# A change to a kernel

A Trainium2 kernel in raw Bass. Each change is traced through the code before it is run; then its result is given, and at the end why.

## The inputs

From the reference program:

~~~python
D_MODEL = 1024
BATCH = 1
SEQ = 512
DEPTH = 1
CHUNK = 64
HEAD_DIM = 64
SB_HEADS = 8
FOX_HEADS = 8
SB_WIDTH = SB_HEADS * HEAD_DIM
FOX_WIDTH = FOX_HEADS * HEAD_DIM
MIX_WIDTH = SB_WIDTH + FOX_WIDTH
FFN_HIDDEN = 2816
Q_BLOCK = 128
N_SUBLAYERS = 3
EPS = 1e-6
IN_COLS = 3 * SB_WIDTH + 4 * FOX_WIDTH + FOX_HEADS
kernel_name = 'hybrid_stickbreak_forgetting_macaron_block'
_drawn_inputs = setup_inputs
def setup_inputs(seed: int = 0) -> dict:
    key = jax.random.key(seed)
    ks = jax.random.split(key, 24)
    f32 = jnp.float32
    def nrm(k, shape, s):
        return jax.random.normal(k, shape, f32) * s
    def gain(k, shape):
        return 1.0 + 0.05 * jax.random.normal(k, shape, f32)
    d = D_MODEL
    return {
        'x': jax.random.normal(ks[0], (BATCH, SEQ, d), f32),
        'c': jax.random.normal(ks[1], (BATCH, d), f32),
        'w_ada': nrm(ks[2], (DEPTH, d, 3 * N_SUBLAYERS * d), 0.5 * d ** -0.5),
        'b_ada': nrm(ks[3], (DEPTH, 3 * N_SUBLAYERS * d), 0.02),
        'g_ffn1': gain(ks[4], (DEPTH, d)),
        'w_ffn1_up': nrm(ks[5], (DEPTH, d, 2 * FFN_HIDDEN), d ** -0.5),
        'w_ffn1_down': nrm(ks[6], (DEPTH, FFN_HIDDEN, d), FFN_HIDDEN ** -0.5),
        'g_mix': gain(ks[7], (DEPTH, d)),
        'w_in': nrm(ks[8], (DEPTH, d, IN_COLS), d ** -0.5),
        'b_forget': 2.0 + 0.5 * jax.random.normal(ks[9], (DEPTH, FOX_HEADS), f32),
        'g_fox_q': gain(ks[10], (DEPTH, HEAD_DIM)),
        'g_fox_k': gain(ks[11], (DEPTH, HEAD_DIM)),
        'g_sb_out': gain(ks[12], (DEPTH, SB_WIDTH)),
        'g_fox_out': gain(ks[13], (DEPTH, FOX_WIDTH)),
        'w_out': nrm(ks[14], (DEPTH, MIX_WIDTH, d), MIX_WIDTH ** -0.5),
        'g_ffn2': gain(ks[15], (DEPTH, d)),
        'w_ffn2_up': nrm(ks[16], (DEPTH, d, 2 * FFN_HIDDEN), d ** -0.5),
        'w_ffn2_down': nrm(ks[17], (DEPTH, FFN_HIDDEN, d), FFN_HIDDEN ** -0.5),
        'g_final': gain(ks[18], (d,)),
    }
def setup_inputs(seed=0):
    import zlib
    import numpy as np
    out = dict(_drawn_inputs(seed))
    spreads = {}
    factors = {'g_ffn1': 7.599,
     'g_mix': 3.992,
     'g_fox_q': 8.0,
     'g_fox_k': 8.0,
     'g_sb_out': 27.889,
     'g_fox_out': 42.478,
     'g_ffn2': 7.903}
    for name, (base, spread) in spreads.items():
        noise = np.random.default_rng([zlib.crc32(name.encode()), seed]).standard_normal(out[name].shape)
        drawn = base * np.exp(spread * noise) if base else spread * noise
        out[name] = __import__('jax').numpy.asarray(drawn.astype(out[name].dtype))
    for name, factor in factors.items():
        out[name] = (out[name] * factor).astype(out[name].dtype)
    return out
~~~

## The kernel

This version passes the check below. Parts that the changes do not touch are left out, as marked.

~~~python
from contextlib import ExitStack
import concourse.bass as bass
from concourse import mybir
ALU = mybir.AluOpType
ACT = mybir.ActivationFunctionType
F32 = mybir.dt.float32
F32R = mybir.dt.float32r
BF16 = mybir.dt.bfloat16
AX_X = mybir.AxisListType.X
EXP_LN_SET = "natural_log_exp_and_others"
P = 128
SEQ = 512
TB = SEQ // P
D = 1024
KC = D // P
FFN = 2816
FC = FFN // P
HD = 64
JOBS = 8
SBJ = 4
EPS = 1e-6
N_IDENT, N_CONSTS = 4, 15
NEG = -(2.0 ** 126)
WS = 1024
DOWN_PARTS = ((0, 8), (8, 8), (16, 6))
# ... lines 26 to 32 stand in the diff
T_DOWN1 = T_UP1 + 2 * FC
T_MIX = T_DOWN1 + 3 * KC
# ... lines 35 to 39 left out
RAW = 4
SPLIT = 2
# ... lines 42 to 105 left out
        c, part, half = queue[0]
# ... lines 107 to 153 left out
        before = units[p - 1] if p else None
# ... lines 155 to 214 left out
):
    ctx = ExitStack()
    with ctx:
        def sem(name):
            return ctx.enter_context(nc.semaphore(name))
# ... lines 220 to 226 left out
        def at(name, shape, dt, offset):
            return nc.alloc_sbuf_tensor_at(name, shape, dt, offset=slab_base + offset)
        def keep(name, shape, dt=F32):
            t = at(name, shape, dt, top[0])
            top[0] += size(shape, dt)
            return t
        slab_base = nc.sbuf_base - 207 * 1024
        xT = keep("xT", [P, KC, SEQ])
        w_raw = keep("w_raw", [P, RAW, WS])
        w_hi = keep("w_hi", [P, SPLIT, WS], F32R)
        w_lo = keep("w_lo", [P, SPLIT, WS], F32R)
        ident = keep("ident", [P, P])
        ident_bf = keep("ident_bf", [P, P], BF16)
# ... lines 240 to 242 left out
        ones = keep("ones", [P, 1])
        rowsel_f = keep("rowsel_f", [HD, JOBS])
        rowsel = keep("rowsel", [HD, JOBS], F32R)
        vcol = keep("vcol", [P, P])
# ... lines 247 to 253 stand in the diff
        small = keep("small", [P, 32])
        tmp_offset = top[0]
        tmp_a = keep("tmp_a", [P, 2, SEQ])
        tmp_b = keep("tmp_b", [P, 2, SEQ])
        tmp = at("tmp", [P, 4, SEQ], F32, tmp_offset)
        ssum = keep("ssum", [P, SEQ])
        rstd = keep("rstd", [P, SEQ])
        h_offset = top[0]
        h_hi = keep("h_hi", [P, KC, SEQ], F32R)
        h_lo = keep("h_lo", [P, KC, SEQ], F32R)
        region = top[0]
        hid_hi = at("hid_hi", [P, FC, SEQ], F32R, region)
# ... lines 266 to 279 stand in the diff
        v_hi = keep("v_hi", [P, 2, 2 * TB, 3, HD], F32R)
        v_lo = keep("v_lo", [P, 2, 2 * TB, 3, HD], F32R)
# ... lines 282 to 298 left out
        wf_lo = at("wf_lo", [P, KC * JOBS + P], F32R, beyond + 3 * SEQ * 4 + 1024)
        wf_raw = at("wf_raw", [P, KC, JOBS], F32, beyond + 3 * SEQ * 4 + 2048)
        assert top[0] <= 207 * 1024
# ... lines 302 to 318 stand in the diff
        w_hi_done, w_lo_done, w_used = sem("w_hi_done"), sem("w_lo_done"), sem("w_used")
        vec_turned, vec_cols = sem("vec_turned"), sem("vec_cols")
        cond_ready = sem("cond_ready")
# ... lines 322 to 328 stand in the diff
        mix_zero = sem("mix_zero")
        wf_split, wf_split_hi, f_logit, f_act, f_dve = (
            sem("wf_split"), sem("wf_split_hi"), sem("f_logit"), sem("f_act"), sem("f_dve"))
        chunk_hi, qk_ready, v_ready = (
            sem("chunk_hi"), sem("qk_ready"), sem("v_ready"))
        g_copy, g_exp, g_ln, g_ready = sem("g_copy"), sem("g_exp"), sem("g_ln"), sem("g_ready")
        s_done, relu_done, abs_done, eneg_done, e_ready, scan_done, d_ready, p_ready_sb = (
            sem("s_done"), sem("relu_done"), sem("abs_done"), sem("eneg_done"), sem("e_ready"),
# ... lines 337 to 350 left out
        up_v = [w.rearrange("o (k p) n -> (o p) k n", p=P) for w in (w_ffn1_up, w_ffn2_up)]
# ... lines 352 to 354 left out
        ada_v = w_ada.rearrange("o (k p) n -> (o p) k n", p=P)
        def col(row, n=1):
            return vcol[:, row:row + n]
        R_BADA, R_G = 0, (NADA, NADA + KC, NADA + 2 * KC)
        R_GO = NADA + 3 * KC
        R_C = R_GO + JOBS
        R_GQ, R_GK = R_C + KC, R_C + KC + 1
        def tile8(buf, slot, k=KC):
            return buf[:, slot, 0:WS].rearrange("p (k n) -> p k n", k=KC)[:, 0:k, :]
# ... lines 364 to 372 left out
            return [(0, slice(1, 5, 3), slice(0, 2)), (1, slice(1, 5, 3), slice(2, 4))]
# ... lines 374 to 380 stand in the diff
            what, n, _, _ = CHUNKS[ci]
# ... lines 382 to 401 left out
        block = ctx.enter_context(nc.Block())
# ... lines 403 to 443 left out
        def _(sp):
            def load_w(t, slot, dst, src):
                sp.wait_ge(w_lo_done, t - RAW + 1)
                sp.dma_start(dst, src).then_inc(w_in_sem[slot], 16)
            def load_up(ffn, base, f, j):
                for half in range(2):
# ... lines 450 to 484 stand in the diff
                for j in range(4):
# ... lines 486 to 491 left out
            for kind, n, _, tile in CHUNKS:
                if kind == "v":
                    c0 = (2 if n < 2 else 5) * 512 + (n % 2) * 256
# ... lines 495 to 497 left out
                else:
                    c0 = (3 * 512 if n >= SBJ else 0) + (n % SBJ) * P + {"q": 0, "k": 512, "g": 3 * 512}[kind]
# ... lines 500 to 520 left out
        def _(pe):
            mm = nc.tensor.matmul
            def three(dst, wh, wl, xh, xl, start, stop, skip=False):
                mm(dst, wh, xh, start=start, stop=False, skip_group_check=skip)
                mm(dst, wh, xl, start=False, stop=False, skip_group_check=skip)
                return mm(dst, wl, xh, start=False, stop=stop, skip_group_check=skip)
            def split_ready(t):
# ... lines 528 to 578 stand in the diff
                    split_ready(base + n)
                return three(bank[2 * (n % 2) + n // 2][:], tile8(hi, n % 2)[:, k, :], tile8(lo, n % 2)[:, k, :],
                             h_hi[:, k, :], h_lo[:, k, :], k == 0, k == KC - 1)
            def first_tiles(base, k, hi2, lo2):
                for n in range(4):
                    last = tile_chunk(base, n, k, hi2, lo2)
# ... lines 585 to 635 stand in the diff
                    n = 4 * i + j
                    pe.wait_ge(x_upd, n + KC - 1)
                    for part, (k0, nk) in enumerate(DOWN_PARTS):
                        t = T_DOWN1 + 3 * j + part
                        split_ready(12 * i + t)
                        if part == 2:
                            pe.wait_ge(hid_done, FC)
                        for k in range(nk):
                            last = three(bank[j % 2][:], tile8(w_hi, t % 2)[:, k, :], tile8(w_lo, t % 2)[:, k, :],
                                         hid_hi[:, k0 + k, :], hid_lo[:, k0 + k, :],
# ... lines 646 to 654 stand in the diff
                             h_hi[:, k, :], h_lo[:, k, :],
# ... lines 656 to 659 left out
            for step in STEPS:
# ... lines 661 to 722 left out
                elif kind == "turn":
# ... lines 724 to 730 left out
                        pe.wait_ge(pt_ready, unit - 1)
# ... lines 732 to 738 stand in the diff
                    last.then_inc(t_done, 1)
# ... lines 740 to 823 left out
        def _(act):
            a = nc.scalar.activation
            def split_hi(t, slot=None, raw=None, used=None):
# ... lines 827 to 836 left out
                else:
                    act.wait_ge(w_used, t - SPLIT + 1)
                a(w_hi[:, s, :], w_raw[:, r, :], ACT.Copy).then_inc(w_hi_done, 1)
            nc.scalar.preload_act_table_set(EXP_LN_SET)
            act.wait_ge(vec_zero, 1)
            for src, row, rows in ((c, R_C, KC), (b_ada, R_BADA, NADA), (g_ffn1, R_G[0], KC), (g_mix, R_G[1], KC),
                                   (g_ffn2, R_G[2], KC), (g_sb_out, R_GO, SBJ), (g_fox_out, R_GO + SBJ, SBJ)):
                act.dma_start(vecs[row:row + rows, :], src.rearrange("o (r p) -> (o r) p", p=P)).then_inc(vec_in, 16)
# ... lines 845 to 865 stand in the diff
                act.wait_ge(xn_done, n + 1)
                a(h_hi[:, k, :], tmp[:, k % 4, :], ACT.Identity,
                  bias=ada[:, 3 * KC * s + k:3 * KC * s + k + 1]).then_inc(h_hi_done, 1)
# ... lines 869 to 872 left out
                        split_first(T_UP2 + 3, w3_hi)
# ... lines 874 to 910 stand in the diff
                    split_hi(t + SPLIT, half, (2 * j + half + SPLIT) % RAW)
                    if half == 0:
                        a(tmp_a[:, j, :], bank[j][:], ACT.Silu).then_inc(silu_done, 1)
                hidden_high(f, j, hid0)
            def hidden_high(f, j, hid0):
# ... lines 916 to 929 stand in the diff
            with act.Fori(1, FC // 2) as i:
# ... lines 931 to 933 left out
            with act.Fori(0, 2) as i:
                for j in range(4):
                    for part in range(3):
                        t = T_DOWN1 + 3 * j + part
# ... lines 938 to 944 stand in the diff
            f_z, f_e = ssum[0:JOBS, :], nrm[0:JOBS, :]
# ... lines 946 to 1075 left out
            for n in range(KC):
                if n < 2:
                    split_hi(n + T_OUT + 4, used=n + T_OUT)
# ... lines 1079 to 1085 stand in the diff
            make_rstd(2)
            for h in range(2):
                act.wait_ge(row_done, h + 1)
                a(gate_row[:, 0, h * 512:(h + 1) * 512], bank[6 + h][:], ACT.Copy).then_inc(row_copied, 1)
# ... lines 1090 to 1125 left out
        def _(dve):
            v = nc.vector
            def split_lo(t, slot=None, raw=None):
# ... lines 1129 to 1131 left out
                v.tensor_tensor(w_lo[:, s, :], w_raw[:, r, :], w_hi[:, s, :].bitcast(F32), ALU.subtract)\
                    .then_inc(w_lo_done, 1)
            v.memset(vecs[:], 0.0).then_inc(vec_zero, 1)
            for buf in (wf_hi, wf_lo):
                v.memset(buf[:].bitcast(F32), 0.0).then_inc(wf_zero, 1)
            def ada_product(k, source, products):
                if k == 0:
                    ins = v.tensor_scalar(ada_acc[:], source, cond[:, 0:1], None, ALU.mult)
                else:
# ... lines 1141 to 1158 stand in the diff
            def x_normed(s, k):
                n = KC * s + k
                if k >= 4:
                    dve.wait_ge(h_done, n - 3)
                v.scalar_tensor_tensor(tmp[:, k % 4, :], xT[:, k, :], amp[:, k:k + 1], rstd[:], ALU.mult, ALU.mult)\
                    .then_inc(xn_done, 1)
            def h_low(n):
                s, k = divmod(n, KC)
                dve.wait_ge(h_hi_done, n + 1)
                v.scalar_tensor_tensor(h_lo[:, k, :], tmp[:, k % 4, :], ada[:, 3 * KC * s + k:3 * KC * s + k + 1],
                                       h_hi[:, k, :].bitcast(F32), ALU.add, ALU.subtract).then_inc(h_done, 1)
            def split_first_lo(t, hi, lo):
                dve.wait_ge(w_hi_done, t + 1)
                v.tensor_tensor(lo[:, t % SPLIT, :], w_raw[:, t % RAW, :], hi[:, t % SPLIT, :].bitcast(F32),
# ... lines 1173 to 1179 stand in the diff
                        h_low(KC * s + k - 1)
# ... lines 1181 to 1273 stand in the diff
            def hidden(base, f, j, hid0, first=False):
                dve.wait_ge(silu_done, hid0 + f + 1)
                dve.wait_ge(w_used, base + 2 * f + 2)
                if not first:
                    dve.wait_ge(hid_done, hid0 + f - 1)
                v.tensor_tensor(tmp_b[:, j, :], tmp_a[:, j, :], bank[2 + j][:], ALU.mult).then_inc(hid_f32, 1)
            with dve.Fori(0, UP_BLOCKS) as i:
                for q in range(4):
                    f, j = 4 * i + 2 + q, q % 2
                    for half in range(2):
                        block_product(i + B_LOOP, 2 * q + half)
# ... lines 1285 to 1291 stand in the diff
                    dve.wait_ge(scan_done, 5 * SBJ)
                v.memset(tmp_a[:, 1, :], 0.0).then_inc(sq_zero, 1)
# ... lines 1294 to 1301 stand in the diff
            v.tensor_copy(wf_hi[:, 0:KC * JOBS], wf_raw[:].rearrange("p k n -> p (k n)")).then_inc(wf_split_hi, 1)
            dve.wait_ge(wf_split_hi, 1)
            v.tensor_tensor(wf_lo[:, 0:KC * JOBS], wf_raw[:].rearrange("p k n -> p (k n)"),
# ... lines 1305 to 1311 stand in the diff
            with dve.Fori(0, 2) as i:
                for j in range(4):
                    n = 4 * i + j
                    for part in range(3):
                        t = T_DOWN1 + 3 * j + part
                        if part == 0:
                            add_squares(1, n, j)
# ... lines 1319 to 1325 stand in the diff
                                           gate[:, bass.ds(n, 1)], xT[:, bass.ds(n, 1), :], ALU.mult, ALU.add)\
                        .then_inc(x_upd, 1)
# ... lines 1328 to 1534 left out
~~~

## The check

Each version is built for the chip and then run in the instruction-level simulator with its race detector on. The run must end, and the outputs must be finite and agree with the reference within bounds. A version can fail by a data race, a semaphore race, a deadlock, NaN or inf, wrong values, a read of memory that it has not written, or a refusal by the build. The simulator fills memory that was never written with NaN and refuses most reads of bytes that still belong to an earlier tile.

## Change 1, to the kernel above

~~~diff
--- before.py
+++ after.py
@@ -26,7 +26,10 @@
 NAT_PARTS = ((0, 2), (2, 2), (4, 1), (5, 1)) + tuple((k, 2) for k in range(6, 22, 2))
 NADA = 9 * KC
 NBLOCK = 9
-B_SHIFT, B_SCALE, B_LOOP = 0, 1, 2
+B_LOOP = 2
+XR_BANK = (0, 1, 2, 3, 1, 3, 1, 3)
+PIECES = ((1, 0), (0, 0), (1, 1), (0, 1))
+SCALE_A, SHIFT_A, SCALE_B, SHIFT_B = range(4)
 UP_BLOCKS = (FC - 2) // 4
 DOWN_CHUNKS = (3, 3, 2, 0)
 T_UP1 = 0
@@ -247,7 +250,6 @@
         ada = keep("ada", [P, NADA])
         amp = keep("amp", [P, KC])
         gate = keep("gate", [P, KC])
-        first_bias = keep("first_bias", [P, 4])
         cond = keep("cond", [P, KC])
         gq8 = keep("gq8", [P, 1])
         b_f = keep("b_f", [JOBS, 1])
@@ -266,14 +268,13 @@
         hid_lo = at("hid_lo", [P, FC, SEQ], F32R, region + FC * SEQ * 4)
         ada_w = at("ada_w", [P, 2, D], F32, region + 2 * FC * SEQ * 4)
         ada_acc = at("ada_acc", [P, D], F32, region + 2 * FC * SEQ * 4 + 2 * D * 4)
-        x_nat = at("x_nat", [P, TB, D], F32, region)
-        xr = at("xr", [P, KC, SEQ], F32, region)
+        xr_nat = at("xr_nat", [P, TB, D], F32, region)
+        x_nat = at("x_nat", [P, TB, D], F32, region + TB * D * 4)
+        xr = at("xr", [P, KC, SEQ], F32, region + TB * D * 4)
         vecs = at("vecs", [P, P], F32, region + 109056)
-        ada_first = at("ada_first", [P, 2, KC, D], F32, region + TB * D * 4)
-        w2_hi = at("w2_hi", [P, SPLIT, WS], F32R, region + TB * D * 4 + 2 * KC * D * 4)
-        w2_lo = at("w2_lo", [P, SPLIT, WS], F32R, region + TB * D * 4 + 2 * KC * D * 4 + SPLIT * WS * 4)
-        w_first = [at(f"w_first{n}", [P, 1, WS], F32, region + (102400, 109568)[n]) for n in range(2)]
-        assert 102400 >= 2 * FC * SEQ * 4 + 3 * D * 4
+        ada_first = at("ada_first", [P, 4, KC, SEQ], F32, region + 2 * TB * D * 4)
+        w2_hi = at("w2_hi", [P, SPLIT, WS], F32R, region)
+        w2_lo = at("w2_lo", [P, SPLIT, WS], F32R, region + SPLIT * WS * 4)
         y = at("y", [P, TB, D], F32, h_offset)
         gfin_row = at("gfin_row", [P, D], F32, h_offset + TB * D * 4)
         top[0] = region
@@ -302,17 +303,15 @@
         assert region + 2 * FC * SEQ * 4 + 3 * D * 4 <= beyond + 3 * SEQ * 4
         bank = [ctx.enter_context(nc.psum_tensor(f"bank{i}", [P, SEQ], F32)) for i in range(8)]
         wf_zero = sem("wf_zero")
-        scale_in = [sem(f"scale_in{k}") for k in range(KC)]
-        shift_in = [sem(f"shift_in{k}") for k in range(KC)]
-        amp_done, xr_done, raw_hi, raw_done, first_used = (
-            sem("amp_done"), sem("xr_done"), sem("raw_hi"), sem("raw_done"), sem("first_used"))
-        bias_summed, bias_col = sem("bias_summed"), sem("bias_col")
+        piece_in = [[sem(f"piece{p}_in{n}") for n in range(KC // 2)] for p in range(4)]
+        nat_sq, nat_ln, nat_rstd, xr_scaled = sem("nat_sq"), sem("nat_ln"), sem("nat_rstd"), sem("xr_scaled")
+        xr_turned, xr_ready = sem("xr_turned"), sem("xr_ready")
+        ada_red, amp_done = sem("ada_red"), sem("amp_done")
         rowsel_done, sq_zero = sem("rowsel_done"), sem("sq_zero")
         cond_e, cond_1, cond_r = sem("cond_e"), sem("cond_1"), sem("cond_r")
         vec_zero, vec_in, fbias_in, wf_in = sem("vec_zero"), sem("vec_in"), sem("fbias_in"), sem("wf_in")
-        x_in = [sem("x_in0"), sem("x_in1")]
+        x_in = [sem(f"x_in{tb}") for tb in range(TB)]
         w_in_sem = [sem(f"w_loaded{i}") for i in range(RAW)]
-        w_first_in = [sem("w_first_in0"), sem("w_first_in1")]
         ada_in = [sem("ada_loaded0"), sem("ada_loaded1")]
         gfin_in = sem("gfin_in")
         consts = sem("consts")
@@ -322,7 +321,7 @@
         x_turned = sem("x_turned")
         x_upd, sq_done, sq_added = sem("x_upd"), sem("sq_done"), sem("sq_added")
         sum_done, ln_done, rstd_done = sem("sum_done"), sem("ln_done"), sem("rstd_done")
-        xn_done, h_full, h_hi_done, h_done = sem("xn_done"), sem("h_full"), sem("h_hi_done"), sem("h_done")
+        xn_done, h_hi_done, h_done = sem("xn_done"), sem("h_hi_done"), sem("h_done")
         ada_mul, ada_col, ada_out, coef = sem("ada_mul"), sem("ada_col"), sem("ada_out"), sem("coef")
         silu_done, hid_f32, hid_hi_done, hid_done = (
             sem("silu_done"), sem("hid_f32"), sem("hid_hi_done"), sem("hid_done"))
@@ -374,7 +373,7 @@
         def blocks(b, which):
             return b[:].rearrange("p (b n) -> p b n", n=P)[:, which, :]
         def landed(t, r):
-            return 4 * t + 16 - 4 * r - (16 if r < 2 else 0)
+            return 4 * t + 16 - 4 * r
         def norm_of(what, j):
             return [n for n, e in enumerate(NORMS) if e[0:2] == (what, j)][0]
         def chunk_read(ci):
@@ -450,35 +449,32 @@
                     load_w(base + 2 * f + half, 2 * j + half, tile8(w_raw, 2 * j + half),
                            up_v[ffn][:, :, bass.ds(f * P + half * FFN, P)])
             def load_up_first(n):
-                dst, landing = (tile8(w_first[n], 0), w_first_in[n]) if n < 2 else (tile8(w_raw, n), w_in_sem[n])
                 c0 = n // 2 * P + n % 2 * FFN
-                sp.dma_start(dst, up_v[0][:, :, c0:c0 + P]).then_inc(landing, 16)
+                sp.dma_start(tile8(w_raw, n), up_v[0][:, :, c0:c0 + P]).then_inc(w_in_sem[n], 16)
             def load_ada(block, k):
-                sp.wait_ge(ada_mul, KC * block + k - 1 - KC)
+                sp.wait_ge(ada_mul, KC * block + k - 1)
                 sp.dma_start(ada_w[:, k % 2, :], ada_v[:, k, bass.ds(block * D, D)]).then_inc(ada_in[k % 2], 16)
-            def load_first_block(block, half, landed):
-                for k in range(KC):
-                    sp.dma_start(ada_first[:, half, k, :], ada_v[:, k, block * D:(block + 1) * D])\
-                      .then_inc(landed[k], 16)
-            def load_x(half):
-                sp.dma_start(x_nat[:, :, half * 512:(half + 1) * 512],
-                             x.rearrange("o (t p) d -> (o p) t d", p=P)[:, :, half * 512:(half + 1) * 512])\
-                  .then_inc(x_in[half], 16)
-            load_x(0)
-            load_x(1)
-            load_first_block(B_SCALE, 0, scale_in)
+            def load_piece(p):
+                block, half = PIECES[p]
+                c0 = block * D + half * SEQ
+                for n in range(KC // 2):
+                    sp.dma_start(ada_first[:, p, 2 * n:2 * n + 2, :], ada_v[:, 2 * n:2 * n + 2, c0:c0 + SEQ])\
+                      .then_inc(piece_in[p][n], 16)
+            for tb in range(TB):
+                sp.dma_start(x_nat[:, tb, :], x[0, tb * P:(tb + 1) * P, :]).then_inc(x_in[tb], 16)
+            load_piece(SCALE_A)
+            load_piece(SHIFT_A)
             for n in range(4):
                 load_up_first(n)
-            load_first_block(B_SHIFT, 1, shift_in)
+            load_piece(SCALE_B)
+            load_piece(SHIFT_B)
             sp.dma_start(b_f[:], b_forget.rearrange("o h -> h o")).then_inc(fbias_in, 16)
             sp.dma_start(wf_raw[:], in_v[:, :, 7 * 512:7 * 512 + JOBS]).then_inc(wf_in, 16)
+            sp.wait_ge(ada_mul, 2 * KC)
             with sp.Fori(0, UP_BLOCKS) as i:
                 for q in range(4):
-                    if q == 1:
-                        sp.wait_ge(bias_summed, 2)
                     load_up(0, T_UP1, 4 * i + 2 + q, q % 2)
                     if q % 2:
-                        sp.wait_ge(w_used, 4)
                         for k in range(2 * q - 2, 2 * q + 2):
                             load_ada(i + B_LOOP, k)
             with sp.Fori(0, 2) as i:
@@ -528,51 +524,78 @@
                 pe.wait_ge(w_lo_done, t + 1)
             def sum_squares(s):
                 b = bank[3 if s == 2 else 6]
-                pe.wait_ge(sq_added, (KC + 1) * s + KC - 1)
+                pe.wait_ge(sq_added, (KC + 1) * s)
                 mm(b[:], ones[:, 0:1].broadcast_to([P, P]), ssum[:], start=True, stop=False)
-                pe.wait_ge(sq_done, KC * (s + 1))
+                pe.wait_ge(sq_done, KC * s)
                 mm(b[:], ones[:, 0:1].broadcast_to([P, P]), tmp_a[:, 1, :], start=False, stop=True)\
                     .then_inc(sum_done, 1)
-            def ada_direct(block, k, landed):
-                pe.wait_ge(landed[k], 16)
-                for j in range(KC):
-                    last = mm(bank[4][:, j:j + 1], ada_first[:, 1 - block, k, j * P:(j + 1) * P], cond[:, k:k + 1],
+            def scale_columns(p, k):
+                if k % 2 == 0:
+                    pe.wait_ge(piece_in[p][k // 2], 16)
+                for j in range(4):
+                    last = mm(bank[4 + p // 2][:, j:j + 1], ada_first[:, p, k, j * P:(j + 1) * P], cond[:, k:k + 1],
                               start=k == 0 and j == 0, stop=k == KC - 1, skip_group_check=True)
                 if k == KC - 1:
                     last.then_inc(ada_col, 1)
-            def ada_columns(products, read):
+            def shift_columns(p):
+                pe.wait_ge(ada_mul, KC * (p // 2 + 1))
+                for j in range(4):
+                    last = mm(bank[6 + p // 2][:, j:j + 1], ada_acc[:, p // 2 * SEQ + j * P:p // 2 * SEQ + (j + 1) * P],
+                              ones[:], start=True, stop=True)
+                last.then_inc(ada_col, 1)
+            def ada_turn(products, read):
                 pe.wait_ge(ada_mul, products)
                 pe.wait_ge(ada_out, read)
                 for j in range(KC):
-                    last = mm(bank[4][:, j:j + 1], ada_acc[:, j * P:(j + 1) * P], ones[:], start=True, stop=True)
+                    last = nc.tensor.transpose(bank[4 + j // 4][:, j % 4 * P:(j % 4 + 1) * P],
+                                               ada_acc[:, j * P:(j + 1) * P], ident[:])
                 last.then_inc(ada_col, 1)
             def warm(n):
                 for _ in range(n):
-                    mm(bank[3][:].rearrange("p (b n) -> p b n", n=P), ident_bf[:],
+                    mm(bank[5][:].rearrange("p (b n) -> p b n", n=P), ident_bf[:],
                        ident_bf[:].rearrange("p (o n) -> p o n", o=1).broadcast_to([P, 4, P]), start=True, stop=True)
+            def turn_x(k):
+                if k >= 4:
+                    pe.wait_ge(x_upd, k - 3)
+                for tb in range(TB):
+                    if k == 0:
+                        pe.wait_ge(x_in[tb], 16)
+                    last = nc.tensor.transpose(bank[k % 4][:, tb * P:(tb + 1) * P],
+                                               x_nat[:, tb, k * P:(k + 1) * P], ident[:])
+                last.then_inc(x_turned, 1)
+            def turn_xr(k):
+                if k < 4:
+                    pe.wait_ge(x_upd, k + 5)
+                else:
+                    pe.wait_ge(xr_ready, k - 3)
+                for tb in range(TB):
+                    if k == 0:
+                        pe.wait_ge(xr_scaled, tb + 1)
+                    last = nc.tensor.transpose(bank[XR_BANK[k]][:, tb * P:(tb + 1) * P],
+                                               xr_nat[:, tb, k * P:(k + 1) * P], ident[:])
+                last.then_inc(xr_turned, 1)
             pe.wait_ge(consts, N_IDENT)
-            for k in range(KC):
-                if k % 4 == 0:
-                    pe.wait_ge(x_in[k // 4], 16)
-                if k >= 2:
-                    pe.wait_ge(sq_done, k - 1)
-                for t in range(TB):
-                    last = nc.tensor.transpose(bank[k % 2][:, t * P:(t + 1) * P],
-                                               x_nat[:, t, k * P:(k + 1) * P], ident[:])
-                last.then_inc(x_turned, 1)
-                if k == 1:
-                    pe.wait_ge(vec_in, 16 * 11)
-                    nc.tensor.transpose(bank[7][:, 0:P], vecs[:], ident[:]).then_inc(vec_turned, 1)
-                if k == 2:
-                    pe.wait_ge(consts, N_CONSTS)
-                    pe.wait_ge(cond_ready, 1)
-                if k >= 3:
-                    ada_direct(B_SCALE, k - 3, scale_in)
-            sum_squares(0)
-            for k in range(KC - 3, KC):
-                ada_direct(B_SCALE, k, scale_in)
-                warm(2)
-            warm(10)
+            warm(12)
+            for k in range(3):
+                turn_x(k)
+            pe.wait_ge(vec_in, 16 * 11)
+            nc.tensor.transpose(bank[7][:, 0:P], vecs[:], ident[:]).then_inc(vec_turned, 1)
+            warm(2)
+            turn_x(3)
+            pe.wait_ge(cond_ready, 1)
+            for k in range(4, KC):
+                scale_columns(SCALE_A, k - 4)
+                warm(1)
+                turn_x(k)
+            for k in range(4, KC):
+                scale_columns(SCALE_A, k)
+                warm(1)
+                turn_xr(k - 4)
+            pe.wait_ge(consts, N_CONSTS)
+            shift_columns(SHIFT_A)
+            for k in range(4, 6):
+                turn_xr(k)
+            warm(4)
             def tile_chunk(base, n, k, hi2, lo2):
                 hi, lo = (w_hi, w_lo) if n < SPLIT else (hi2, lo2)
                 if k == 0:
@@ -585,51 +608,38 @@
                     if k == KC - 1:
                         last.then_inc(w_used, 1)
             def first_pair(f, k):
-                pe.wait_ge(raw_done, k + 1)
+                pe.wait_ge(h_done, k + 1)
                 for n in (2 * f, 2 * f + 1):
                     last = tile_chunk(T_UP1, n, k, w2_hi, w2_lo)
                     if k == KC - 1:
                         last.then_inc(w_used, 1)
-                    elif f == 1 and n == 3:
-                        last.then_inc(first_used, 1)
-            def shift_bias(f):
-                for n in (2 * f, 2 * f + 1):
-                    for k in range(KC):
-                        raw = tile8(w_first[n], 0) if n < 2 else tile8(w_raw, n)
-                        last = mm(bank[6 + f][:, n:n + 1], raw[:, k, :], ada[:, k:k + 1], start=n % 2 == 0 and k == 0,
-                                  stop=k == KC - 1, skip_group_check=True)
-                last.then_inc(bias_summed, 1)
-            for n in range(2):
-                for k in range(3):
-                    pe.wait_ge(raw_done, k + 1)
-                    tile_chunk(T_UP1, n, k, w2_hi, w2_lo)
-            for k in range(3):
+            for k in range(4):
+                first_pair(0, k)
+                if k < 2:
+                    turn_xr(6 + k)
+            for k in range(4):
+                if k == 0:
+                    pe.wait_ge(xr_ready, KC)
                 first_pair(1, k)
-            for k in range(3, KC):
+                scale_columns(SCALE_B, 2 * k)
+                scale_columns(SCALE_B, 2 * k + 1)
+            shift_columns(SHIFT_B)
+            for k in range(4, KC):
                 first_pair(0, k)
-            for k in range(3, KC):
                 first_pair(1, k)
-                if k == 4:
-                    ada_columns(KC, B_SCALE)
-                if k > 5:
-                    if k == 6:
-                        pe.wait_ge(ada_out, 2)
-                    shift_bias(k - 6)
-            def up_pair(base, f, j, hid0, fresh=False):
+            def up_pair(base, f, j, hid0):
                 for half in range(2):
                     split_ready(base + 2 * f + half)
                     if half == 0:
                         pe.wait_ge(hid_f32, hid0 + f - 1)
                     for k in range(KC):
-                        if fresh and half == 0:
-                            pe.wait_ge(h_done, k + 1)
                         last = three(bank[2 * half + j][:], tile8(w_hi, half)[:, k, :], tile8(w_lo, half)[:, k, :],
                                      h_hi[:, k, :], h_lo[:, k, :], k == 0, k == KC - 1)
                     last.then_inc(w_used, 1)
             with pe.Fori(0, UP_BLOCKS) as i:
                 for q in range(4):
-                    up_pair(T_UP1, 4 * i + 2 + q, q % 2, 0, q == 0)
-                ada_columns(KC * i + 2 * KC, i + B_LOOP)
+                    up_pair(T_UP1, 4 * i + 2 + q, q % 2, 0)
+                ada_turn(KC * i + 3 * KC, i + 4)
             pe.wait_ge(hid_done, FC - 1)
             with pe.Fori(0, 2) as i:
                 for j in range(4):
@@ -646,9 +656,10 @@
                                          part == 0 and k == 0, k0 + k == FC - 1)
                         last.then_inc(w_used, 1)
                         if j == 3 and part == 0:
-                            ada_columns(KC * i + (UP_BLOCKS + 2) * KC, i + B_LOOP + UP_BLOCKS)
+                            ada_turn(KC * i + (UP_BLOCKS + 3) * KC, i + 4 + UP_BLOCKS)
             sum_squares(1)
             pe.wait_ge(wf_split, 1)
+            pe.wait_ge(ada_out, NBLOCK + 2)
             for k in range(KC):
                 pe.wait_ge(h_done, KC + k + 1)
                 last = three(bank[5][:], wf_hi[:, k * JOBS:k * JOBS + P], wf_lo[:, k * JOBS:k * JOBS + P],
@@ -732,7 +743,7 @@
                     elif unit == 1:
                         pe.wait_ge(f_act, 1)
                     else:
-                        pe.wait_ge(ada_out, NBLOCK)
+                        pe.wait_ge(ada_out, NBLOCK + 2)
                     for b in range(4):
                         last = nc.tensor.transpose(bank[4 + unit % 2][:, b * P:(b + 1) * P],
                                                    tmp_b[:, unit % 2, b * P:(b + 1) * P], ident[:])
@@ -845,21 +856,32 @@
             for src, row in ((g_fox_q, R_GQ), (g_fox_k, R_GK)):
                 for h in range(2):
                     act.dma_start(vecs[row:row + 1, h * HD:(h + 1) * HD], src).then_inc(vec_in, 16)
-            for k in range(KC):
+            def square_nat(tb):
+                act.wait_ge(x_in[tb], 16)
+                a((tmp_a if tb % 2 == 0 else tmp_b)[:].rearrange("p b n -> p (b n)"), x_nat[:, tb, :], ACT.Square,
+                  accum_out=small[:, 16 + tb:17 + tb]).then_inc(nat_sq, 1)
+            def keep_x(k):
                 act.wait_ge(x_turned, k + 1)
-                a(xT[:, k, :], bank[k % 2][:], ACT.Copy).then_inc(x_upd, 1)
-                if k >= 2:
-                    act.wait_ge(sq_added, k - 1)
-                a(tmp_a[:, k % 2, :], bank[k % 2][:], ACT.Square).then_inc(sq_done, 1)
-                if k == 1:
-                    act.wait_ge(vec_turned, 1)
-                    a(vcol[:], bank[7][:, 0:P], ACT.Copy).then_inc(vec_cols, 1)
-                    act.wait_ge(vec_cols, 1)
-                    a(cond[:], col(R_C, KC), ACT.Exp, scale=-1.0).then_inc(cond_e, 1)
+                a(xT[:, k, :], bank[k % 4][:], ACT.Copy).then_inc(x_upd, 1)
+            for tb in range(TB):
+                if tb >= 2:
+                    act.wait_ge(nat_sq, tb - 1)
+                square_nat(tb)
+            act.wait_ge(nat_sq, TB)
+            a(small[:, 20:24], small[:, 16:20], ACT.Ln, bias=EPS, scale=1.0 / D).then_inc(nat_ln, 1)
+            act.wait_ge(nat_ln, 1)
+            a(small[:, 20:24], small[:, 20:24], ACT.Exp, scale=-0.5).then_inc(nat_rstd, 1)
+            keep_x(0)
+            act.wait_ge(vec_turned, 1)
+            a(vcol[:], bank[7][:, 0:P], ACT.Copy).then_inc(vec_cols, 1)
+            act.wait_ge(vec_cols, 1)
+            a(cond[:], col(R_C, KC), ACT.Exp, scale=-1.0).then_inc(cond_e, 1)
+            for k in range(1, KC):
+                keep_x(k)
             def make_rstd(s):
-                act.wait_ge(sum_done, s + 1)
+                act.wait_ge(sum_done, s)
                 a(rstd[:], bank[3 if s == 2 else 6][:], ACT.Ln, bias=EPS, scale=1.0 / D).then_inc(ln_done, 1)
-                act.wait_ge(ln_done, s + 1)
+                act.wait_ge(ln_done, s)
                 a(rstd[:], rstd[:], ACT.Exp, scale=-0.5).then_inc(rstd_done, 1)
             def make_h_chunk(s, k):
                 n = KC * s + k
@@ -874,37 +896,37 @@
             def split_first(t, hi):
                 act.wait_ge(w_in_sem[t % RAW], landed(t, t % RAW))
                 a(hi[:, t % SPLIT, :], w_raw[:, t % RAW, :], ACT.Copy).then_inc(w_hi_done, 1)
-            def raw_high(k):
-                act.wait_ge(xr_done, k + 1)
-                a(h_hi[:, k, :], xr[:, k, :], ACT.Copy, scale=amp[:, k:k + 1]).then_inc(raw_hi, 1)
+            def keep_xr(k):
+                act.wait_ge(xr_turned, k + 1)
+                if k == 0:
+                    act.wait_ge(x_turned, KC)
+                a(xr[:, k, :], bank[XR_BANK[k]][:], ACT.Copy).then_inc(xr_ready, 1)
             def split_up(n):
-                act.wait_ge(w_first_in[n] if n < 2 else w_in_sem[n], 16)
-                a((w_hi if n < 2 else w2_hi)[:, n % SPLIT, :], w_first[n][:, 0, :] if n < 2 else w_raw[:, n, :], ACT.Copy)\
-                    .then_inc(w_hi_done, 1)
-            def make_h_first(k):
+                act.wait_ge(w_in_sem[n], 16)
+                if n == 2:
+                    act.wait_ge(xr_turned, KC)
+                a((w_hi if n < 2 else w2_hi)[:, n % SPLIT, :], w_raw[:, n, :], ACT.Copy).then_inc(w_hi_done, 1)
+            def h_high(k):
                 act.wait_ge(xn_done, k + 1)
-                if k == KC - 1:
-                    act.wait_ge(w_used, 2 * SPLIT)
-                else:
-                    act.wait_ge(first_used, k + 1)
-                a(h_hi[:, k, :], xr[:, k, :], ACT.Identity, bias=ada[:, k:k + 1]).then_inc(h_hi_done, 1)
+                a(h_hi[:, k, :], tmp[:, k % 4, :], ACT.Copy).then_inc(h_hi_done, 1)
             def silu_first(f):
-                act.wait_ge(bias_col, f + 1)
-                a(tmp_a[:, f, :], bank[f][:], ACT.Silu, bias=first_bias[:, 2 * f:2 * f + 1]).then_inc(silu_done, 1)
-            make_rstd(0)
-            act.wait_ge(amp_done, 1)
-            raw_high(0)
-            raw_high(1)
+                act.wait_ge(w_used, 2 * f + 1)
+                act.wait_ge(h_done, KC)
+                a(tmp_a[:, f, :], bank[f][:], ACT.Silu).then_inc(silu_done, 1)
+            for k in range(4):
+                keep_xr(k)
             split_up(0)
-            raw_high(2)
+            h_high(0)
+            keep_xr(4)
+            h_high(1)
             split_up(1)
-            raw_high(3)
-            raw_high(4)
+            keep_xr(5)
+            h_high(2)
+            keep_xr(6)
+            h_high(3)
+            keep_xr(7)
             split_up(2)
-            raw_high(5)
-            raw_high(6)
             split_up(3)
-            raw_high(7)
             def up_chunk(base, f, j, hid0):
                 for half in range(2):
                     t = base + 2 * f + half
@@ -916,14 +938,12 @@
                 act.wait_ge(hid_f32, hid0 + f + 1)
                 a(hid_hi[:, bass.ds(f, 1), :], tmp_b[:, j:j + 1, :], ACT.Copy).then_inc(hid_hi_done, 1)
             nc.scalar.preload_act_table_set("silu_and_others")
+            for k in range(4, KC):
+                h_high(k)
             split_hi(2 * SPLIT, used=0)
-            for k in range(4):
-                make_h_first(k)
+            silu_first(0)
             split_hi(2 * SPLIT + 1, used=1)
-            make_h_first(4)
-            silu_first(0)
-            for k in range(5, KC):
-                make_h_first(k)
+            act.wait_ge(w_used, 4)
             hidden_high(0, 0, 0)
             silu_first(1)
             hidden_high(1, 1, 0)
@@ -938,7 +958,7 @@
                         split_hi(12 * i + t + SPLIT, (t + SPLIT) % SPLIT, (t + SPLIT) % RAW)
                     n = 4 * i + j
                     act.wait_ge(x_upd, n + KC + 1)
-                    act.wait_ge(sq_added, n + KC)
+                    act.wait_ge(sq_added, n + 1)
                     a(tmp_a[:, j % 2:j % 2 + 1, :], xT[:, bass.ds(n, 1), :], ACT.Square).then_inc(sq_done, 1)
             make_rstd(1)
             make_h(1)
@@ -1079,7 +1099,7 @@
                 elif n >= 4:
                     split_hi(n + T_OUT + SPLIT)
                 act.wait_ge(x_upd, n + 2 * KC + 1)
-                act.wait_ge(sq_added, n + 2 * KC + 1)
+                act.wait_ge(sq_added, n + KC + 2)
                 a(tmp_a[:, n % 2, :], xT[:, n, :], ACT.Square).then_inc(sq_done, 1)
             act.wait_ge(w_used, T_OUT + 4)
             split_first(T_UP2 + 2, w3_hi)
@@ -1141,18 +1161,41 @@
                     dve.wait_ge(ada_mul, products)
                     ins = v.scalar_tensor_tensor(ada_acc[:], source, cond[:, k:k + 1], ada_acc[:], ALU.mult, ALU.add)
                 ins.then_inc(ada_mul, 1)
-            def shift_product(k):
-                dve.wait_ge(shift_in[k], 16)
-                ada_product(k, ada_first[:, 1, k, :], k)
+            def shift_product(p, k):
+                c0 = p // 2 * SEQ
+                if k % 2 == 0:
+                    dve.wait_ge(piece_in[p][k // 2], 16)
+                if k == 0:
+                    ins = v.tensor_scalar(ada_acc[:, c0:c0 + SEQ], ada_first[:, p, 0, :], cond[:, 0:1], None, ALU.mult)
+                else:
+                    dve.wait_ge(ada_mul, KC * (p // 2) + k)
+                    ins = v.scalar_tensor_tensor(ada_acc[:, c0:c0 + SEQ], ada_first[:, p, k, :], cond[:, k:k + 1],
+                                                 ada_acc[:, c0:c0 + SEQ], ALU.mult, ALU.add)
+                ins.then_inc(ada_mul, 1)
+            def piece_sum(p):
+                block, half = PIECES[p]
+                c0 = block * KC + half * 4
+                dve.wait_ge(ada_col, p + 1)
+                v.tensor_tensor(ada[:, c0:c0 + 4], bank[4 + p // 2 + 2 * (p % 2)][:, 0:4], vcol[:, c0:c0 + 4], ALU.add)\
+                    .then_inc(ada_out, 1)
+            def first_amp(half):
+                dve.wait_ge(ada_out, 2 * half + 1)
+                v.scalar_tensor_tensor(amp[:, 4 * half:4 * half + 4], ada[:, KC + 4 * half:KC + 4 * half + 4], 1.0,
+                                       vcol[:, R_G[0] + 4 * half:R_G[0] + 4 * half + 4], ALU.add, ALU.mult)\
+                    .then_inc(amp_done, 1)
             def block_product(block, k):
                 dve.wait_ge(ada_in[k % 2], 64 * block + 16 * (k // 2) - 112)
-                ada_product(k, ada_w[:, k % 2, :], KC * block + k - KC)
+                ada_product(k, ada_w[:, k % 2, :], KC * block + k)
             def ada_sum(block, columns):
                 dve.wait_ge(ada_col, columns)
-                v.tensor_tensor(ada[:, bass.ds(KC * block, KC)], bank[4][:, 0:KC], vcol[:, bass.ds(KC * block, KC)], ALU.add)\
+                for half in range(2):
+                    v.tensor_reduce(small[:, 16 + 4 * half:20 + 4 * half],
+                                           bank[4 + half][:].rearrange("p (j n) -> p j n", n=P), AX_X, ALU.add).then_inc(ada_red, 1)
+                dve.wait_ge(ada_red, 2 * columns - 8)
+                v.tensor_tensor(ada[:, bass.ds(KC * block, KC)], small[:, 16:24], vcol[:, bass.ds(KC * block, KC)], ALU.add)\
                     .then_inc(ada_out, 1)
             def coefficients(s):
-                dve.wait_ge(ada_out, 3 * s + 2)
+                dve.wait_ge(ada_out, 3 * s + 4)
                 v.scalar_tensor_tensor(amp[:], ada[:, (3 * s + 1) * KC:(3 * s + 2) * KC], 1.0, col(R_G[s], KC),
                                        ALU.add, ALU.mult).then_inc(coef, 1)
                 dve.wait_ge(coef, s)
@@ -1173,7 +1216,7 @@
                                 ALU.subtract)\
                     .then_inc(w_lo_done, 1)
             def normed(s):
-                dve.wait_ge(rstd_done, s + 1)
+                dve.wait_ge(rstd_done, s)
                 for k in range(KC):
                     x_normed(s, k)
                     if k:
@@ -1181,93 +1224,77 @@
                     if s == 2 and k == 1:
                         split_first_lo(T_UP2 + 3, w3_hi, w3_lo)
                 h_low(KC * s + KC - 1)
-            for k in range(KC):
-                dve.wait_ge(sq_done, k + 1)
-                if k == 0:
-                    v.tensor_copy(ssum[:], tmp_a[:, 0, :]).then_inc(sq_added, 1)
-                elif k < KC - 1:
-                    dve.wait_ge(sq_added, k)
-                    v.tensor_tensor(ssum[:], ssum[:], tmp_a[:, k % 2, :], ALU.add).then_inc(sq_added, 1)
-                if k == 1:
-                    dve.wait_ge(cond_e, 1)
-                    v.tensor_scalar(cond[:], cond[:], 1.0, None, ALU.add).then_inc(cond_1, 1)
-                    dve.wait_ge(cond_1, 1)
-                    v.reciprocal(cond[:], cond[:]).then_inc(cond_r, 1)
-                    dve.wait_ge(cond_r, 1)
-                    dve.wait_ge(vec_cols, 1)
-                    v.tensor_tensor(cond[:], cond[:], col(R_C, KC), ALU.mult).then_inc(cond_ready, 1)
-                if k == 3:
-                    dve.wait_ge(consts, N_CONSTS)
-                    v.tensor_copy(rowsel[:], rowsel_f[:]).then_inc(rowsel_done, 1)
-            def raw_low(k):
-                dve.wait_ge(raw_hi, k + 1)
-                v.scalar_tensor_tensor(h_lo[:, k, :], xr[:, k, :], amp[:, k:k + 1], h_hi[:, k, :].bitcast(F32),
-                                       ALU.mult, ALU.subtract).then_inc(raw_done, 1)
             def split_up(n):
                 dve.wait_ge(w_hi_done, n + 1)
                 hi, lo = (w_hi, w_lo) if n < 2 else (w2_hi, w2_lo)
-                v.tensor_tensor(lo[:, n % SPLIT, :], w_first[n][:, 0, :] if n < 2 else w_raw[:, n, :],
-                                hi[:, n % SPLIT, :].bitcast(F32), ALU.subtract).then_inc(w_lo_done, 1)
-            def scaled(k):
-                dve.wait_ge(raw_done, k + 1)
-                v.tensor_scalar(xr[:, k, :], xr[:, k, :], amp[:, k:k + 1], None, ALU.mult).then_inc(xn_done, 1)
+                v.tensor_tensor(lo[:, n % SPLIT, :], w_raw[:, n, :], hi[:, n % SPLIT, :].bitcast(F32), ALU.subtract)\
+                    .then_inc(w_lo_done, 1)
+            def h_full(k):
+                dve.wait_ge(xr_ready, k + 1)
+                if k >= 4:
+                    dve.wait_ge(h_done, k - 3)
+                v.tensor_scalar(tmp[:, k % 4, :], xr[:, k, :], amp[:, k:k + 1], ada[:, k:k + 1], ALU.mult, ALU.add)\
+                    .then_inc(xn_done, 1)
             def h_low_first(k):
                 dve.wait_ge(h_hi_done, k + 1)
-                v.scalar_tensor_tensor(h_lo[:, k, :], xr[:, k, :], ada[:, k:k + 1], h_hi[:, k, :].bitcast(F32),
-                                       ALU.add, ALU.subtract).then_inc(h_done, 1)
+                v.tensor_tensor(h_lo[:, k, :], tmp[:, k % 4, :], h_hi[:, k, :].bitcast(F32), ALU.subtract)\
+                    .then_inc(h_done, 1)
             def hidden_first(f):
-                dve.wait_ge(bias_summed, f + 1)
-                v.tensor_copy(first_bias[:, 2 * f:2 * f + 2], bank[6 + f][:, 2 * f:2 * f + 2]).then_inc(bias_col, 1)
-                dve.wait_ge(bias_col, f + 1)
                 dve.wait_ge(silu_done, f + 1)
                 dve.wait_ge(w_used, 2 * f + 2)
-                v.scalar_tensor_tensor(tmp_b[:, f, :], bank[2 + f][:], first_bias[:, 2 * f + 1:2 * f + 2], tmp_a[:, f, :],
-                                       ALU.add, ALU.mult).then_inc(hid_f32, 1)
+                v.tensor_tensor(tmp_b[:, f, :], tmp_a[:, f, :], bank[2 + f][:], ALU.mult).then_inc(hid_f32, 1)
             def hidden_low(f, j, hid0):
                 dve.wait_ge(hid_hi_done, hid0 + f + 1)
                 v.tensor_tensor(hid_lo[:, bass.ds(f, 1), :], tmp_b[:, j:j + 1, :],
                                 hid_hi[:, bass.ds(f, 1), :].bitcast(F32), ALU.subtract).then_inc(hid_done, 1)
-            dve.wait_ge(rstd_done, 1)
+            dve.wait_ge(cond_e, 1)
+            v.tensor_scalar(cond[:], cond[:], 1.0, None, ALU.add).then_inc(cond_1, 1)
+            dve.wait_ge(cond_1, 1)
+            v.reciprocal(cond[:], cond[:]).then_inc(cond_r, 1)
+            dve.wait_ge(cond_r, 1)
+            dve.wait_ge(vec_cols, 1)
+            v.tensor_tensor(cond[:], cond[:], col(R_C, KC), ALU.mult).then_inc(cond_ready, 1)
+            dve.wait_ge(nat_rstd, 1)
+            for tb in range(TB):
+                v.tensor_scalar(xr_nat[:, tb, :], x_nat[:, tb, :], small[:, 20 + tb:21 + tb], None, ALU.mult)\
+                    .then_inc(xr_scaled, 1)
+            dve.wait_ge(consts, N_CONSTS)
+            v.tensor_copy(rowsel[:], rowsel_f[:]).then_inc(rowsel_done, 1)
+            dve.wait_ge(cond_ready, 1)
             for k in range(KC):
-                v.tensor_tensor(xr[:, k, :], xT[:, k, :], rstd[:], ALU.mult).then_inc(xr_done, 1)
-            ada_sum(B_SCALE, 1)
-            dve.wait_ge(ada_out, 1)
-            v.scalar_tensor_tensor(amp[:], ada[:, KC:2 * KC], 1.0, col(R_G[0], KC), ALU.add, ALU.mult).then_inc(amp_done, 1)
+                shift_product(SHIFT_A, k)
+            piece_sum(SCALE_A)
+            first_amp(0)
+            piece_sum(SHIFT_A)
             dve.wait_ge(amp_done, 1)
-            dve.wait_ge(xr_done, KC)
-            raw_low(0)
+            dve.wait_ge(ada_out, 2)
+            h_full(0)
+            h_full(1)
+            h_low_first(0)
             split_up(0)
-            raw_low(1)
             split_up(1)
-            raw_low(2)
-            raw_low(3)
+            h_full(2)
+            h_low_first(1)
+            h_full(3)
+            h_low_first(2)
+            h_low_first(3)
             split_up(2)
-            raw_low(4)
             split_up(3)
-            raw_low(5)
-            shift_product(0)
-            raw_low(6)
-            shift_product(1)
-            raw_low(7)
-            for k in range(2, KC):
-                shift_product(k)
-            ada_sum(B_SHIFT, 2)
-            dve.wait_ge(ada_out, 2)
-            scaled(0)
-            for k in range(1, 4):
-                scaled(k)
-                h_low_first(k - 1)
+            for k in range(KC):
+                shift_product(SHIFT_B, k)
+            piece_sum(SCALE_B)
+            first_amp(1)
+            piece_sum(SHIFT_B)
+            dve.wait_ge(amp_done, 2)
+            dve.wait_ge(ada_out, 4)
+            for k in range(4, KC):
+                h_full(k)
+                if k > 4:
+                    h_low_first(k - 1)
+            h_low_first(KC - 1)
             split_lo(2 * SPLIT)
-            scaled(4)
-            h_low_first(3)
             hidden_first(0)
-            scaled(5)
-            h_low_first(4)
             split_lo(2 * SPLIT + 1)
-            for k in range(6, KC):
-                scaled(k)
-                h_low_first(k - 1)
-            h_low_first(KC - 1)
             hidden_low(0, 0, 0)
             hidden_first(1)
             hidden_low(1, 1, 0)
@@ -1285,7 +1312,7 @@
                         split_lo(T_UP1 + 2 * f + half + SPLIT, half, (2 * j + half + SPLIT) % RAW)
                     hidden(T_UP1, f, j, 0)
                     hidden_low(f, j, 0)
-                ada_sum(i + B_LOOP, i + B_LOOP + 1)
+                ada_sum(i + B_LOOP, i + 5)
             def start_squares(s):
                 dve.wait_ge(hid_f32, FC)
                 if s == 2:
@@ -1294,8 +1321,8 @@
                 v.memset(ssum[:], 0.0).then_inc(sq_added, 1)
             def add_squares(s, n, j):
                 dve.wait_ge(sq_zero, s)
-                dve.wait_ge(sq_done, n + KC * s)
-                dve.wait_ge(sq_added, n + KC + (KC + 1) * (s - 1))
+                dve.wait_ge(sq_done, n + KC * (s - 1))
+                dve.wait_ge(sq_added, n + 1 + (KC + 1) * (s - 1))
                 v.tensor_tensor(ssum[:], ssum[:], tmp_a[:, (j + 1) % 2, :], ALU.add).then_inc(sq_added, 1)
             dve.wait_ge(wf_in, 16)
             dve.wait_ge(wf_zero, 2)
@@ -1305,7 +1332,7 @@
                             wf_hi[:, 0:KC * JOBS].bitcast(F32), ALU.subtract)\
                 .then_inc(wf_split, 1)
             g0 = 2 * KC
-            dve.wait_ge(ada_out, 3)
+            dve.wait_ge(ada_out, 5)
             v.tensor_scalar(gate[:], ada[:, g0:g0 + KC], 0.5, None, ALU.mult).then_inc(gacc_done, 1)
             start_squares(1)
             dve.wait_ge(gacc_done, 1)
@@ -1319,7 +1346,7 @@
                         if part < DOWN_CHUNKS[j]:
                             block_product(i + B_LOOP + UP_BLOCKS, sum(DOWN_CHUNKS[:j]) + part)
                         if j == 3 and part == 1:
-                            ada_sum(i + B_LOOP + UP_BLOCKS, i + B_LOOP + UP_BLOCKS + 1)
+                            ada_sum(i + B_LOOP + UP_BLOCKS, i + 5 + UP_BLOCKS)
                         split_lo(12 * i + t + SPLIT, (t + SPLIT) % SPLIT, (t + SPLIT) % RAW)
                     dve.wait_ge(w_used, 12 * i + T_DOWN1 + 3 * j + 3)
                     v.scalar_tensor_tensor(xT[:, bass.ds(n, 1), :], bank[j % 2][:].rearrange("p (o s) -> p o s", o=1),
~~~

### Trace

1. Hunks in order.
- Constants: `XR_BANK`, `PIECES` and four piece indices are new; `first_bias` goes.
- Region: `xr_nat` at 0, `x_nat` and `xr` both at 16384, `ada_first` at 32768 (65536 bytes), `w2_hi`/`w2_lo` at 0 and 8192; `w_first` goes.
- Semaphores: `piece_in`, `nat_*`, `xr_scaled`, `xr_turned`, `xr_ready`, `ada_red` and four `x_in` arrive.
- SP: loads by token block and by piece; `landed` and the `load_ada` wait change.
- PE: `scale_columns` (banks 4, 5), `shift_columns` (6, 7), `ada_turn` (4, 5), `warm` in bank 5, `turn_x`, `turn_xr`, and a new first-pair order.
- ACT: squares of natural x, `keep_x`, `keep_xr`, `h_high`; `make_rstd` counts drop by one.
- DVE: `shift_product`, `piece_sum`, `first_amp`, `h_full`, a reduction in `ada_sum`, shifted counts.

2. Region overlaps. `xr` covers `x_nat`. `keep_xr(0)` waits `x_turned` 8, and `xr_turned` 1 came after PE waited `xr_scaled` 4, so both PE and DVE have finished with `x_nat`; ACT's own squares finished at `nat_sq` 4. `w2_hi` covers `xr_nat`, and `split_up(2)` waits `xr_turned` KC. `ada_w` (90112..98304) covers SHIFT_B rows 4..7 (81920..98304), and SP has `sp.wait_ge(ada_mul, 2 * KC)` before the loop. `hid_hi` f=0,1 covers `w2_hi`; `act.wait_ge(w_used, 4)` stands before `hidden_high(0, 0, 0)`. These hold.

3. Weight landing. The first four tiles now go straight into `w_raw[n]`, 16 each. `landed(4, 0)` = 32, the second load of slot 0. That load waits `w_lo_done` 1, set after both ACT and DVE have read slot 0. Two loads of one slot are therefore never in flight together.

4. Ada counts. Shift products give 16. Block 2, k=0 waits `ada_in` 64*2-112 = 16; k=2 waits 32. `load_ada(2, 2)` waits `ada_mul` 17, which is product 0 done. `ada_turn` at i=0 waits 24 and `ada_out` 4; `ada_sum(2, 5)` waits `ada_red` 2*5-8 = 2. After five up blocks there are 56 products and `ada_out` 9; the first down turn waits 64 and 9. The end is `ada_out` 11 = NBLOCK + 2, which the later waits use. The totals agree, and `small[16:24]` is rewritten only after PE has seen the previous `ada_out`.

5. Flags in banks 4 and 5. `scale_columns` starts only at k=0, j=0. The Trainium skill's PSUM page says such a matmul clears the bits of the whole bank on the written quadrants, so columns 1..3 overwrite once and then accumulate. `warm` in bank 5 runs between SCALE_A matmuls, which sit in bank 4; no `warm` follows the SCALE_B start. Bank 7 is rewritten by `shift_columns(SHIFT_B)` after `ada_mul` 16, and DVE had waited `vec_cols` before that.

6. `turn_x`, banks k % 4. k=4 waits `x_upd` 1, exactly the `keep_x(0)` read of bank 0; k=7 waits 4 for bank 3. The first use of `ident_bf` moved ahead to `N_IDENT`; the constant-building lines are left out, so this cannot be decided here.

7. `turn_xr`, k<4. Bank k last held x chunk k+4, read by `keep_x(k+4)`, which makes `x_upd` k+5. The wait is `x_upd, k + 5`, so it fits.

8. `turn_xr`, k>=4: `pe.wait_ge(xr_ready, k - 3)` with `XR_BANK = (0, 1, 2, 3, 1, 3, 1, 3)`. Is the previous occupant read? Required against given:
- k=4, bank 1, previous chunk 1, needs `xr_ready` 2, waits 1.
- k=5, bank 3, previous chunk 3, needs 4, waits 2.
- k=6, bank 1, previous chunk 4, needs 5, waits 3.
- k=7, bank 3, previous chunk 5, needs 6, waits 4.
The wait suits banks k % 4, not this table.

9. Does another wait order k=4? Between `turn_xr(3)` and `turn_xr(4)` PE runs `scale_columns`, `pe.wait_ge(consts, N_CONSTS)` and `shift_columns(SHIFT_A)`, which waits `ada_mul` 8. The DVE products behind that count wait on `cond_ready`, `nat_rstd`, `consts` and `piece_in`. None comes from a `keep_xr`; `nat_rstd` and `cond_e` are earlier on ACT. So after `xr_ready` 1 PE may transpose into bank 1 while ACT's `a(xr[:, 1, :], bank[1][:], ACT.Copy)` is still to read it. k=5 likewise reaches bank 3 with only two copies known done, while `keep_xr(3)` may be pending.

10. The later two. Before k=6, `first_pair(0, 0)` needs `w_lo_done` 2, hence `w_hi_done` 2, and ACT's `split_up(1)` stands after `keep_xr(4)` on a FIFO queue; that one is covered. Before k=7, `h_done` 2 needs `h_hi_done` 2, and `h_high(1)` stands ahead of `keep_xr(5)`; bank 3 is again open.

11. How would it show? In time, ACT may well finish its copies during DVE's eight products, so values could come out right. The skill's PSUM page says a TensorE write and a ScalarE read of one bank and quadrant at once collide, and asks for a semaphore guard by bank. The check reports accesses that nothing orders, whatever the timing.

12. Remaining places. `first_pair(1, 0)` waits `xr_ready` KC before banks 1 and 3. `first_pair(0, 0)` reaches banks 0 and 2 after `h_done` 1, which follows `keep_xr(0..3)` on ACT. `silu_first` waits `h_done` KC before overwriting `tmp`, which shares bytes with `tmp_a`. `sum_squares(1)` wants `sq_added` 9 (one memset and eight adds) and `sq_done` 8; both are reached. No cycle appears: ACT's `keep_xr(4)` needs `turn_xr(4)`, which needs only `keep_xr(0)` and the products.

13. Weighing. The unordered pair at bank 1, `turn_xr(4)` against `keep_xr(1)`, comes first, with bank 3 at k=5 and k=7 behind it. It lies on every schedule as a missing order. The `ident_bf` question is undecided and ranks below. The forecast is a data race in PSUM.

Verdict before the run: it fails with a data race (chance of passing: 6 in 100).

### Result

The version failed with a data race.

~~~text
PsumBankConflict: PSUM bank conflict (core 0): PE WRITE(bank1) and the earlier Activation READ(bank1) both use PSUM bank 1, partitions 0-31, and nothing orders them: the earlier instruction is Activation instruction #29 and engine PE is only synchronized with Activation instructions through #28.
Prior Instruction I-4718 : ACT Activation wait:S[xr_turned]>=2 out=[dt.float32@xr_82_set+512:[[4096, 128], [1, 512]]] in=[dt.float32@bank1_set:[[512, 128], [1, 512]], 0, 1, 0] func=ActivationFunctionType.Copy  update:S[xr_ready]++1
Current Instruction I-1007 :  PE Matmult wait:S[xr_ready]>=1 out=[dt.float32@bank1_set:[[512, 128], [1, 128]]] in=[dt.float32@ident_53_set:[[128, 128], [1, 128]], dt.float32@xr_nat_80_set+512:[[4096, 128], [1, 128]]] start_tensor_calc=True stop_tensor_calc=True is_transpose=True tile_size=(128, 128) tile_position=(0, 0) 
~~~

## Trying a fix

Step 8 found this fault, with step 9 ruling out another order. Activation's read of `bank1` on `xr_turned` 2 is `keep_xr(1)`; PE's write on `xr_ready` 1 is `turn_xr(4)`. The wait must cover 2, 4, 5 and 6 copies; `k - 1` gives 3, 4, 5, 6.

~~~diff
--- before.py
+++ after.py
@@ -568,5 +568,5 @@
                     pe.wait_ge(x_upd, k + 5)
                 else:
-                    pe.wait_ge(xr_ready, k - 3)
+                    pe.wait_ge(xr_ready, k - 1)
                 for tb in range(TB):
                     if k == 0:
~~~

Every reuse of banks 1 and 3 now follows the copy of its previous chunk, k=4 with one copy to spare. No cycle appears: copies 0 to 3 need only earlier turns, copy 4 needs turn 4, and copy 5 needs turn 5 plus `h_high(1)`, whose inputs precede turn 7. Left-out waits and the shifted counts further on were not reached by the failing run, so a second fault remains possible. Chance of passing: 74 in 100.

The patched version passed the check.

The run confirms that PE's reuse of banks 1 and 3 is now ordered; it tested the four waits together, and the patched version was not run on a chip. The patch cures the fault by adding real order. At k=4 it waits for `keep_xr(2)` too, giving up that overlap. "The wait must cover 2, 4, 5 and 6 copies" is too strict: at k=6 `split_up(1)` already ordered `keep_xr(4)`. The list of needs in the try is short: copy 4 also stands behind `split_up(0)` and `h_high(0)`, which need nothing of PE from turn 4 on, so no cycle follows.

## Why change 1 failed

The deciding rule is the message's: two engines may not use one PSUM bank on the same partitions with nothing to order them. Before the change the x transposes wrote `bank[k % 2]` behind `pe.wait_ge(sq_done, k - 1)`, which counted ACT's last read two chunks back.

The Trainium skill's PSUM page says that such a collision of a TensorE write with a ScalarE read mostly gives the reader wrong data. The hazard is therefore real on a chip; whether the two overlap in time there was not tried.

The trace in hindsight. The forecast was right. Step 8 decided it, and step 9 closed the other routes to an order.

Step 2 is false in "SHIFT_B rows 4..7 (81920..98304)": that range is all eight rows, and rows 4..7 are 90112..98304. The overlap and its wait stand.

Step 12 is false in "needs only `keep_xr(0)` and the products": on PE, `turn_xr(4)` also stands behind the `scale_columns(SCALE_A, k)` calls, which wait on `piece_in`. No cycle follows.

Step 9 is false in placing `scale_columns` between `turn_xr(3)` and `turn_xr(4)`: the last SCALE_A call, at k=7, stands before `turn_xr(3)`, and only the `consts` wait and `shift_columns(SHIFT_A)` lie between. The missing order stands.

Step 6 rested on left-out lines for `ident_bf`; the patched version keeps that order and passed, so the simulator clears it. The patch also closes the gaps at k=5 and k=7, with waits of 4 and 6.

To carry over. When PSUM tiles reuse banks in turn, by a table or a modulus, work out for each index which earlier tile held that bank, and check that some wait ahead of the write, its own or an earlier one, covers that tile's last read.
